# Conditioned two-layer trunk: convolution block, retention block, two gated feed-forward networks

A Trainium2 kernel in Tile, and a series of changes to it. Each change is traced through the code, then its result is given.

The kernel runs 256 main tokens and 256 context tokens through a convolution layer and a gated feed-forward layer. It then runs the main tokens through a four-head retention layer and a second feed-forward layer. Most matrix products are three TensorE matmuls on high and low halves, made for the weights by `split_hi` and `split_lo`, with sums in the PSUM tiles of `acc`. The depthwise convolution is a loop over eight channel chunks whose taps are shared between TensorE, VectorE, and a ScalarE and GpSimd pair, with many instructions held in code order by `pin`. Conditioning vectors in `mods` come from `ada_block` on TensorE and from `ada_rows` on VectorE, filled in between other work. Each tag has a fixed number of slots, and tracked dependencies between the writers and readers of each tile order the engines.

## The inputs

The reference program's inputs, by name, type and shape:

~~~text
x: float32 [1, 256, 1024]
c: float32 [1, 1024]
ctx: float32 [1, 256, 1024]
c_ctx: float32 [1024]
ada_w: float32 [2, 1024, 6144]
ada_b: float32 [2, 6144]
norm_mix: float32 [2, 1024]
norm_ffn: float32 [2, 1024]
conv_w1: float32 [1, 1024, 2048]
conv_b1: float32 [1, 2048]
conv_dw: float32 [1, 31, 1024]
conv_dw_b: float32 [1, 1024]
conv_norm: float32 [1, 1024]
conv_w2: float32 [1, 1024, 1024]
ret_w_in: float32 [1, 1024, 6144]
ret_decay_f: float32 [1, 4]
ret_decay_b: float32 [1, 4]
ret_w_out: float32 [1, 2048, 1024]
att_w_qkv: float32 [0, 1024, 1536]
att_q_norm: float32 [0, 64]
att_k_norm: float32 [0, 64]
att_sink: float32 [0, 16]
att_w_o: float32 [0, 1024, 1024]
ffn_w_gu: float32 [2, 1024, 5632]
ffn_w_down: float32 [2, 2816, 1024]
~~~

## The kernel

This version passes the check below.

~~~python
from contextlib import ExitStack
import numpy as np
import concourse.bass as bass
from concourse import mybir
from concourse._compat import with_exitstack
F32 = mybir.dt.float32
F32R = mybir.dt.float32r
I32 = mybir.dt.int32
AF = mybir.ActivationFunctionType
ALU = mybir.AluOpType
PSUM = bass.MemoryType.PSUM
P = 128
D = 1024
KC = D // P
TOK = 256
TAPS = 31
PAD = TAPS // 2
HID = 2816
HC = HID // P
HEADS = 4
DK = 256
DV = 512
EPS = 1e-6
CST_W = 292
_SM = {}
_o = 0
for _n, _w in (("cT", 256), ("ab", 96), ("ng", 32), ("b1", 16), ("dw", KC * TAPS), ("dwb", 8),
               ("cn", 8), ("dec", 8)):
    _SM[_n] = (_o, _o + _w)
    _o += _w
SMALL_W = _o
ADA_PAIRS = [(f, 8 + f) for f in range(8)]
ADA_PAIRS += [(16 + 2 * i, 17 + 2 * i) for i in range(4)]
ADA_PAIRS += [(24 + f, 32 + f) for f in range(8)]
K_PAIRS = 2
GROUPS = [0, 3, 3, 3, 3, 3, 5, 5]
POOL = [7, 7, 7, 7, 7, 7, 6, 5]
MAXG = 5
LATE = (5, 6, 7)
GLU_DVE = (7,)
FIRST = 18
CUT = 7
LO_DVE = (2, 3, 4, 5, 6, 7)
MEAN_AT = 4
Z4 = 1
WSPLIT = 4
K4 = 5
YW = TOK + 2 * PAD
FILL = [0, 0, 0, 0, 0, 0, 2, 2]
T2 = 5
@with_exitstack
def trunk_kernel(ctx: ExitStack, tc, x_in, ctx_in, cond, small, consts, rope, dist, ada, adat,
                 w1a, w1b, dwd, w2, gu0, dn0, dn0l, wqk, wv, wg, wo, gu1, dn1, out):
    nc = tc.nc
    cp = ctx.enter_context(tc.tile_pool(name="cp", bufs=1))
    wp = ctx.enter_context(tc.tile_pool(name="wp", bufs=3))
    pA = ctx.enter_context(tc.tile_pool(name="pA", bufs=1))
    sp = ctx.enter_context(tc.tile_pool(name="sp", bufs=2))
    ps = ctx.enter_context(tc.tile_pool(name="ps", bufs=1, space=PSUM))
    pss = ExitStack()
    psa = pss.enter_context(tc.tile_pool(name="psa", bufs=1, space=PSUM))
    acc_pool = [psa, 4]
    def acc(name):
        return acc_pool[0].tile([P, 512], F32, tag="acc", name=name, bufs=acc_pool[1])
    def aux(name):
        return ps.tile([P, 512], F32, tag="aux", name=name, bufs=2)
    one = cp.tile([P, 1], F32, name="one")
    nc.gpsimd.memset(one, 1.0)
    tabl = cp.tile([P, 1], F32, name="tabl")
    nc.scalar.activation(tabl, one, AF.Silu)
    sm = cp.tile([P, SMALL_W], F32, name="sm")
    nc.scalar.dma_start(sm, small)
    cst = cp.tile([P, CST_W], F32, name="cst")
    nc.scalar.dma_start(cst, consts)
    ident = cst[:, 0:128]
    sel = cst[:, 128:130]
    neg_mean0 = cst[:, 130:258]
    mean32 = cst[:, 258:290]
    sel2 = cst[:, 290:292]
    def smc(n):
        a, b = _SM[n]
        return sm[:, a:b]
    res = cp.tile([P, 4, D], F32, name="res")
    def load_tokens(src, t0):
        for t in range(2):
            nc.sync.dma_start(res[:, t0 + t, :], src[t * P:(t + 1) * P, :])
    load_tokens(x_in, 0)
    mods = [cp.tile([P, 48, 2], F32, name=f"mods{l}") for l in range(2)]
    modA = [[cp.tile([P, KC, 2], F32, name=f"modA{l}{j}") for j in range(2)] for l in range(2)]
    ab = smc("ab").rearrange("p (l c) -> p l c", l=2)
    ng = smc("ng").rearrange("p (l c) -> p l c", l=4)
    csil = cp.tile([P, KC, 32], F32, name="csil")
    nc.scalar.activation(csil.rearrange("p k c -> p (k c)"), smc("cT"), AF.Silu)
    pin = tc.keep_in_program_order
    def load(src, n=2048, name="w", also=lambda i: None):
        raw = wp.tile([P, 2048], F32, tag="raw", name="raw_" + name)
        also(nc.sync.dma_start(raw[:, :n], src))
        return raw
    def split_hi(raw, n, name, also=lambda i: None):
        out_ = []
        for c in range(0, n, 1024):
            m = min(1024, n - c)
            hi = wp.tile([P, 1024], F32R, tag="wh", name="wh_" + name, bufs=WSPLIT)
            lo = wp.tile([P, 1024], F32R, tag="wl", name="wl_" + name, bufs=WSPLIT)
            also(nc.scalar.activation(hi[:, :m], raw[:, c:c + m], AF.Copy))
            out_.append((hi, lo))
        return out_
    def split_lo(raw, n, parts, eng=None, also=lambda i: None):
        for i, (hi, lo) in enumerate(parts):
            c = 1024 * i
            m = min(1024, n - c)
            also((eng or nc.vector).tensor_tensor(lo[:, :m], raw[:, c:c + m], hi[:, :m].bitcast(F32), op=ALU.subtract))
    def weights(src, n=2048, name="w", also=lambda i: None):
        raw = load(src, n, name)
        parts = split_hi(raw, n, name, also)
        split_lo(raw, n, parts, None, also)
        return parts
    def kview(ws, width):
        per_ = 1024 // width
        def at(k, c=slice(0, None)):
            w = ws[k // per_]
            o = (k % per_) * width
            stop = width if c.stop is None else c.stop
            return w[0][:, o + c.start:o + stop], w[1][:, o + c.start:o + stop]
        return at
    def mm3(o, a, b, first, last, also=lambda i: None):
        also(nc.tensor.matmul(o, a[0], b[0], start=first, stop=False))
        also(nc.tensor.matmul(o, a[0], b[1], start=False, stop=False))
        also(nc.tensor.matmul(o, a[1], b[0], start=False, stop=last))
    def rsqrt(a, y, shape):
        i1 = sp.tile(shape, I32, tag="rs_i", name="rs_i")
        nh = sp.tile(shape, F32, tag="rs_h", name="rs_h")
        tt = sp.tile(shape, F32, tag="rs_t", name="rs_t")
        nc.vector.tensor_scalar(i1, a.bitcast(I32), 1, None, op0=ALU.arith_shift_right)
        nc.vector.tensor_scalar(y.bitcast(I32), i1, -1.0, 1597463007.0, op0=ALU.mult, op1=ALU.add)
        nc.vector.tensor_scalar(nh, a, -0.5, None, op0=ALU.mult)
        for _ in range(3):
            nc.vector.tensor_tensor(tt, y, y, op=ALU.mult)
            nc.vector.tensor_tensor(tt, tt, nh, op=ALU.mult)
            nc.vector.scalar_tensor_tensor(y, tt, 1.5, y, op0=ALU.add, op1=ALU.mult)
    ada_k4 = [False]
    def ada_load(i):
        if ada_k4[0] and i % 2:
            raw = [sp.tile([P, 1024], F32, tag="k4", name=f"raw_ada{i}", bufs=K4) for _ in range(2)]
            for hf in range(2):
                nc.sync.dma_start(raw[hf], ada[i, :, 1024 * hf:1024 * hf + 1024])
        else:
            r = load(ada[i], name=f"ada{i}")
            raw = [r[:, 0:1024], r[:, 1024:2048]]
        return [r.rearrange("p (k c) -> p k c", c=256) for r in raw]
    def ada_block(i, raw=None):
        raw = ada_load(i) if raw is None else raw
        pa = aux(f"ada{i}")
        for k in range(KC):
            j = k % 4
            nc.tensor.matmul(pa[32 * j:32 * j + 32, 0:256], csil[:, k, :], raw[k // 4][:, j, :],
                             start=(k < 4), stop=(k >= 4))
        sb = sp.tile([P, 256], F32, tag="adasb", name="adasb")
        nc.scalar.activation(sb, pa[:, 0:256], AF.Copy)
        for h in range(2):
            nc.tensor.matmul(pa[:, 256 + 2 * h:258 + 2 * h], sb[:, 128 * h:128 * h + 128], sel,
                             start=True, stop=True)
        for h in range(2):
            c = ADA_PAIRS[i][h]
            nc.scalar.activation(mods[0][:, c, :], pa[:, 256 + 2 * h:258 + 2 * h], AF.Identity,
                                 bias=ab[:, 0, c:c + 1])
    def mod_scale(l, j, f0=0, f1=KC):
        c = 8 if j == 0 else 32
        g = ng[:, 2 * l + j, f0:f1].unsqueeze(2).to_broadcast([P, f1 - f0, 2])
        nc.vector.scalar_tensor_tensor(modA[l][j][:, f0:f1, :], mods[l][:, c + f0:c + f1, :], 1.0, g,
                                       op0=ALU.add, op1=ALU.mult)
    def mod_AB(l, j, f, s):
        c = (0 if j == 0 else 24) + f
        return modA[l][j][:, f, s:s + 1], mods[l][:, c, s:s + 1]
    dr = ctx.enter_context(tc.tile_pool(name="dr", bufs=1, space=bass.MemoryType.DRAM))
    gate_rows = {}
    def gate_to_rows(l, j):
        c = 16 if j == 0 else 40
        pt = aux(f"gr{l}{j}")
        cs = sp.tile([P, 2, KC], F32, tag="gcs", name="gcs")
        nc.scalar.activation(cs, mods[l][:, c:c + KC, :].rearrange("p c s -> p s c"), AF.Copy)
        nc.tensor.transpose(pt[0:16, 0:P], cs.rearrange("p s c -> p (s c)"), ident)
        sb = sp.tile([16, P], F32, tag="grow", name="grow")
        nc.scalar.activation(sb, pt[0:16, 0:P], AF.Copy)
        d = dr.tile([2, D], F32, name=f"grd{l}{j}")
        nc.sync.dma_start(d.rearrange("s (c p) -> (s c) p", p=P), sb)
        gate_rows[l, j] = d
    def gate_bc(l, j, s):
        g = sp.tile([P, D], F32, tag="k4", name=f"gate{l}{j}{s}", bufs=K4)
        nc.sync.dma_start(g, gate_rows[l, j][s:s + 1, :].to_broadcast([P, D]))
        return g
    def normed(tiles, xt=None):
        n = len(tiles)
        outs = [xt[:, i, :] if xt is not None else sp.tile([P, D], F32, tag="k4", name="xn", bufs=K4)
                for i in range(n)]
        ss = sp.tile([P, n], F32, tag="ss", name="ss")
        for i, t in enumerate(tiles):
            nc.scalar.activation(outs[i], res[:, t, :], AF.Square, accum_out=ss[:, i:i + 1])
        a = sp.tile([P, n], F32, tag="rs_a", name="rs_a")
        rstd = sp.tile([P, n], F32, tag="rstd", name="rstd")
        nc.vector.tensor_scalar(a, ss, 1.0 / D, EPS, op0=ALU.mult, op1=ALU.add)
        rsqrt(a, rstd, [P, n])
        for i, t in enumerate(tiles):
            nc.vector.tensor_scalar(outs[i], res[:, t, :], rstd[:, i:i + 1], None, op0=ALU.mult)
        return outs
    def new_act(pool, name):
        return (pool.tile([P, KC, 512], F32R, tag="ah", name="ah_" + name),
                pool.tile([P, KC, 512], F32R, tag="al", name="al_" + name))
    def t2(name):
        return sp.tile([P, 512], F32, tag="t2", name=name, bufs=T2)
    def split_to(hi, lo, t):
        nc.vector.tensor_copy(hi, t)
        nc.vector.tensor_tensor(lo, t, hi.bitcast(F32), op=ALU.subtract)
    def norm(l, j, s, tiles, h, c0):
        xs = normed(tiles)
        w = P * len(tiles)
        fb = 512 // w
        for f0 in range(0, KC, fb):
            pt = aux(f"tr{l}{j}{s}").rearrange("p (f t) -> p f t", f=fb)
            for fi in range(fb):
                for i, xn in enumerate(xs):
                    nc.tensor.transpose(pt[:, fi, P * i:P * i + P], xn[:, P * (f0 + fi):P * (f0 + fi + 1)], ident)
            t = t2("tmod").rearrange("p (f t) -> p f t", f=fb)
            for fi in range(fb):
                A, B = mod_AB(l, j, f0 + fi, s)
                nc.scalar.activation(t[:, fi, :], pt[:, fi, :], AF.Identity, scale=A, bias=B)
            split_to(h[0][:, f0:f0 + fb, c0:c0 + w], h[1][:, f0:f0 + fb, c0:c0 + w], t)
    def residual(t, n, pacc, gate):
        tmp = t2("rtmp")
        sl = slice(512 * n, 512 * n + 512)
        nc.vector.tensor_tensor(tmp, pacc, gate[:, sl], op=ALU.mult)
        nc.vector.tensor_tensor(res[:, t, sl], res[:, t, sl], tmp, op=ALU.add)
    cvs = ExitStack()
    cv = cvs.enter_context(tc.tile_pool(name="cv", bufs=1))
    h = new_act(pA, "h0")
    load_tokens(ctx_in, 2)
    ada0 = ada_load(0)
    xn4 = cv.tile([P, 4, D], F32, tag="big", name="xn4")
    xs = normed([0, 1], xn4[:, 0:2, :]) + normed([2, 3], xn4[:, 2:4, :])
    b1 = smc("b1")
    dw = smc("dw").rearrange("p (c t) -> p c t", c=KC)
    dwb = smc("dwb")
    cn = smc("cn")
    pa0 = [(acc(f"a{p}"), acc(f"g{p}")) for p in range(K_PAIRS)]
    for f in range(KC):
        ada_block(f, ada0 if f == 0 else None)
        mod_scale(0, 0, f, f + 1)
        pt = aux("tr_start")
        for i in range(4):
            nc.tensor.transpose(pt[:, P * i:P * i + P], xs[i][:, P * f:P * f + P], ident)
        t = t2("tmod")
        for s in range(2):
            A, B = mod_AB(0, 0, f, s)
            nc.scalar.activation(t[:, TOK * s:TOK * s + TOK], pt[:, TOK * s:TOK * s + TOK], AF.Identity,
                                 scale=A, bias=B)
        split_to(h[0][:, f, :], h[1][:, f, :], t)
        wh, wl = weights(w1a[f], n=256 * K_PAIRS, name=f"w1a{f}")[0]
        for p in range(K_PAIRS):
            for g in range(2):
                c = slice(256 * p + 128 * g, 256 * p + 128 * g + 128)
                mm3(pa0[p][g], (wh[:, c], wl[:, c]), (h[0][:, f, :], h[1][:, f, :]), f == 0, f == KC - 1)
    yc = cv.tile([P, KC, 512], F32, tag="big", name="yc")
    def glu_gate(ch, pg):
        sg = cv.tile([P, 512], F32, tag="sg", name="sg", bufs=1)
        pin(nc.scalar.activation(sg, pg, AF.Sigmoid, bias=b1[:, KC + ch:KC + ch + 1]))
        return sg.rearrange("p (s t) -> p s t", s=2)
    def glu(ch, pa, sg):
        y = cv.tile([P, 2, YW], F32, tag="y", name="y", bufs=4)
        nc.gpsimd.memset(y[:, :, 0:PAD], 0.0)
        nc.gpsimd.memset(y[:, :, PAD + TOK:], 0.0)
        yv = y[:, :, PAD:PAD + TOK]
        av = pa.rearrange("p (s t) -> p s t", s=2)
        if ch in GLU_DVE:
            pin(nc.vector.scalar_tensor_tensor(yv, av, b1[:, ch:ch + 1], sg, op0=ALU.add, op1=ALU.mult))
        else:
            pin(nc.scalar.activation(yv, av, AF.Identity, bias=b1[:, ch:ch + 1]))
            pin(nc.gpsimd.tensor_tensor(yv, yv, sg, op=ALU.mult))
        return y
    def shifted(ch, y):
        yd = dr.tile([4, 32, 2 * YW], F32, name=f"yd{ch}")
        nc.sync.dma_start(yd.rearrange("q c t -> (q c) t"), y.rearrange("p s t -> p (s t)"))
        n = GROUPS[ch]
        dg = cv.tile([P, MAXG, 4, 32], F32, tag="dg", name="dg", bufs=2)
        nc.sync.dma_start(dg[:, :n], dwd[:, ch, :n])
        z4 = cv.tile([P, 4, 2 * YW], F32, tag="z4", name="z4", bufs=Z4)
        w = 2 * YW - 3
        for s in range(4):
            nc.sync.dma_start(z4[32 * s:32 * s + 32, :, 0:w], yd[:, :, s:s + w].rearrange("q c t -> c q t"))
        return z4, dg
    def dwconv_pe(ch, zd):
        cb = psa.tile([P, 512], F32, tag="cv", name=f"cv{ch}", bufs=2)
        n = GROUPS[ch]
        for g in range(n):
            z4, dg = zd
            for q in range(4):
                m = z4[:, q, :].rearrange("p (s t) -> p s t", s=2)[:, :, 4 * g:4 * g + TOK]
                pin(nc.tensor.matmul(cb[32 * q:32 * q + 32, :], dg[:, g, q, :], m,
                                     start=(g == 0), stop=(g == n - 1)))
        return cb
    def tap(ch, y, j):
        return y[:, :, j:j + TOK], dw[:, ch, j:j + 1]
    def dwconv_pool(ch, y, negm0):
        pacc = cv.tile([P, 2, TOK], F32, tag="pacc", name="pacc", bufs=3)
        a, w = tap(ch, y, TAPS - 1)
        pin(nc.scalar.activation(pacc, a, AF.Identity, scale=w, bias=dwb[:, ch:ch + 1]))
        for j in range(TAPS - POOL[ch], TAPS - 1):
            a, w = tap(ch, y, j)
            pr = cv.tile([P, 2, TOK], F32, tag="pr", name="pr", bufs=3)
            pin(nc.scalar.activation(pr, a, AF.Copy, scale=w))
            pin(nc.gpsimd.tensor_tensor(pacc, pacc, pr, op=ALU.add))
        if negm0 is not None:
            pin(nc.gpsimd.tensor_tensor(pacc, pacc, negm0.rearrange("p (s t) -> p s t", s=2), op=ALU.add))
        return pacc
    def dwconv_dve(ch, y, pacc, cb, j0=0, j1=TAPS):
        late = ch in LATE
        dst = lacc[ch] if late else cb
        cacc = dst.rearrange("p (s t) -> p s t", s=2)
        b = 4 * GROUPS[ch]
        e = TAPS - POOL[ch]
        for j in range(max(b, j0), min(e, j1)):
            a, w = tap(ch, y, j)
            if j == b and (late or b == 0):
                pin(nc.vector.tensor_scalar(cacc, a, w, None, op0=ALU.mult))
            else:
                pin(nc.vector.scalar_tensor_tensor(cacc, a, w, cacc, op0=ALU.mult, op1=ALU.add))
        if j1 >= e:
            o = yc[:, ch, :].rearrange("p (s t) -> p s t", s=2)
            pin(nc.vector.tensor_tensor(o, pacc, cacc, op=ALU.add))
            if late:
                pin(nc.vector.tensor_tensor(o, o, cb.rearrange("p (s t) -> p s t", s=2), op=ALU.add))
    ada_k4[0] = True
    todo = list(range(8, 20))
    def fill(n):
        for _ in range(min(n, len(todo))):
            ada_block(todo.pop(0))
    pst = aux("stats")
    sqs = {}
    def square(ch):
        sqs[ch] = cv.tile([P, 512], F32, tag="sq", name="sq", bufs=4)
        pin(nc.scalar.activation(sqs[ch], yc[:, ch, :], AF.Square))
    def stats(ch):
        for i, src in enumerate((yc[:, ch, :], sqs.pop(ch))):
            q = 2 * (ch % 2) + i
            pin(nc.tensor.matmul(pst[32 * q:32 * q + 32, :], mean32, src, start=(ch < 2), stop=(ch >= KC - 2)))
    ys, zs4, cbs = {}, {}, {}
    def pair_half(ch, g, dst, w):
        c = slice(128 * g, 128 * g + 128)
        for k in range(KC):
            mm3(dst, w(k, c), (h[0][:, k, :], h[1][:, k, :]), k == 0, k == KC - 1, pin)
    def provisional_mean():
        pm = aux("mean0")
        pin(nc.tensor.matmul(pm, neg_mean0, yc[:, 0, :], start=True, stop=True))
        negm0 = cv.tile([P, 512], F32, name="negm0")
        pin(nc.scalar.activation(negm0, pm, AF.Copy))
        return negm0
    def centre(c):
        pin(nc.gpsimd.tensor_tensor(yc[:, c, :], yc[:, c, :], negm0, op=ALU.add))
    w2w = [None, None]
    def load_w2(n, eng=None, also=lambda i: None):
        raws = [load(w2[n, i], name=f"w2_{n}{i}") for i in range(2)]
        parts = [split_hi(raws[i], 2048, f"w2_{n}{i}", also) for i in range(2)]
        for i in range(2):
            split_lo(raws[i], 2048, parts[i], eng, also)
        w2w[n] = kview(parts[0] + parts[1], 512)
    w1w = {}
    def w1_hi(ch):
        raw = load(w1b[ch - K_PAIRS], name=f"w1b{ch}")
        w1w[ch] = (raw, split_hi(raw, 2048, f"w1b{ch}", pin))
    def w1_lo(ch):
        raw, parts = w1w[ch]
        split_lo(raw, 2048, parts, nc.vector if ch in LO_DVE else nc.gpsimd, pin)
        w1w[ch] = kview(parts, 256)
    paccs = {}
    negm0 = None
    lacc = {}
    sgs = [glu_gate(p, pa0[p][1]) if p == 0 else None for p in range(K_PAIRS)]
    for step in range(KC + 2):
        c = step - 2
        if step < KC:
            if step < K_PAIRS:
                pa, pg = pa0[step]
                sg = sgs[step] or glu_gate(step, pg)
            else:
                pa, pg = acc(f"a{step}"), acc(f"g{step}")
                pair_half(step, 1, pg, w1w[step])
                sg = glu_gate(step, pg)
        if c >= 0:
            cbs[c] = dwconv_pe(c, zs4.pop(c))
            if step > KC:
                stats(4)
                stats(5)
        if K_PAIRS <= step < KC:
            pair_half(step, 0, pa, w1w.pop(step))
        if step == MEAN_AT:
            negm0 = provisional_mean()
        if MEAN_AT + 1 < step < KC:
            stats(2 * (step - MEAN_AT - 2))
            stats(2 * (step - MEAN_AT - 2) + 1)
        if step == KC - 1:
            cut = 4 * GROUPS[c] + CUT
            lacc[c] = acc(f"lacc{c}")
            dwconv_dve(c, ys[c], None, cbs[c], 0, cut)
        if step < KC:
            ys[step] = glu(step, pa, sg)
            zs4[step] = shifted(step, ys[step]) if GROUPS[step] else None
            if step == KC - 1:
                pin(nc.scalar.activation(tabl, one, AF.Silu))
        if c in LATE and c not in lacc:
            lacc[c] = acc(f"lacc{c}")
        nxt = step + 2 if K_PAIRS <= step + 2 < KC else None
        if nxt:
            w1_hi(nxt)
        if 0 <= step - 1 < KC:
            paccs[step - 1] = dwconv_pool(step - 1, ys[step - 1], negm0)
        if c == 0:
            dwconv_dve(c, ys[c], paccs[c], cbs[c], 0, FIRST)
            w1_lo(nxt)
            dwconv_dve(c, ys.pop(c), paccs.pop(c), cbs.pop(c), FIRST)
        elif c > 0:
            dwconv_dve(c, ys.pop(c), paccs.pop(c), cbs.pop(c), cut if step == KC - 1 else 0)
        if c and nxt:
            w1_lo(nxt)
        if step == MEAN_AT + 1:
            for i in range(MEAN_AT - 1):
                centre(i)
        if MEAN_AT < step < KC:
            i = 2 * (step - MEAN_AT - 1)
            square(i)
            if step < KC - 1:
                square(i + 1)
        if step >= KC:
            if step > KC:
                load_w2(0, nc.gpsimd, pin)
            square(step - 3)
            if step > KC:
                square(KC - 1)
        if c >= 0:
            fill(FILL[c])
    for i in range(6, KC):
        stats(i)
    gate_to_rows(0, 0)
    srow = t2("srow")
    nc.scalar.activation(srow, pst, AF.Copy)
    ptk = aux("stats_t")
    for t in range(4):
        nc.tensor.matmul(ptk[:, 2 * t:2 * t + 2], srow[:, P * t:P * t + P], sel2, start=True, stop=True)
    pmd = aux("mean_bc")
    for q in range(4):
        nc.tensor.matmul(pmd[32 * q:32 * q + 32, :], sel2[:, 0:1].to_broadcast([P, 32]), srow, start=True, stop=True)
    mb = cv.tile([P, 512], F32, tag="sq", name="mb", bufs=4)
    nc.scalar.activation(mb, pmd, AF.Copy)
    for ch in range(KC):
        nc.gpsimd.tensor_tensor(yc[:, ch, :], yc[:, ch, :], mb, op=ALU.subtract)
    st = cv.tile([P, 4, 2], F32, name="st")
    nc.vector.tensor_copy(st.rearrange("p t i -> p (t i)"), ptk[:, 0:8])
    md, vv = st[:, :, 0], st[:, :, 1]
    def token_row(cols, name):
        pb = aux(name)
        for t in range(4):
            for q in range(4):
                nc.tensor.matmul(pb[32 * q:32 * q + 32, P * t:P * t + P], cols[:, t:t + 1].to_broadcast([P, 32]), ident,
                                 start=True, stop=True)
        return pb
    mq = cv.tile([P, 4], F32, name="mq")
    va = cv.tile([P, 4], F32, name="va")
    rn = cv.tile([P, 4], F32, name="rn")
    nc.vector.tensor_tensor(mq, md, md, op=ALU.mult)
    nc.vector.scalar_tensor_tensor(va, vv, EPS, mq, op0=ALU.add, op1=ALU.subtract)
    rsqrt(va, rn, [P, 4])
    prs = token_row(rn, "rstd_bc")
    z = new_act(pA, "z")
    for ch in range(KC):
        zt = t2("zt")
        nc.vector.tensor_tensor(zt, yc[:, ch, :], prs, op=ALU.mult)
        zs = t2("zs")
        nc.scalar.activation(zs, zt, AF.Silu, scale=cn[:, ch:ch + 1])
        split_to(z[0][:, ch, :], z[1][:, ch, :], zs)
    ada_k4[0] = False
    cvs.close()
    pss.close()
    acc_pool[:] = [ctx.enter_context(tc.tile_pool(name="psb", bufs=1, space=PSUM)), 6]
    pB = ctx.enter_context(tc.tile_pool(name="pB", bufs=1))
    fill(len(todo))
    mod_scale(0, 1)
    gates = [gate_bc(0, 0, 0), gate_bc(0, 0, 1)]
    ads = ExitStack()
    ad = ads.enter_context(tc.tile_pool(name="ad", bufs=1))
    crow = ad.tile([P, 2, D], F32, name="crow")
    nc.scalar.dma_start(crow.rearrange("p s k -> p (s k)"), cond[0:1, :].to_broadcast([P, 2 * D]))
    nc.scalar.activation(crow, crow, AF.Silu)
    nc.gpsimd.memset(mods[1], 0.0)
    junk = ad.tile([P, D], F32, name="junk")
    def ada_rows(i):
        l, c0 = (0, 40 + 2 * i) if i < 4 else (1, 2 * (i - 4))
        raw = load(adat[i], name=f"adat{i}").rearrange("p (c k) -> p c k", c=2)
        both = l == 0 or c0 < 2 * KC
        for c in range(2):
            for s in range(2 if both else 1):
                nc.vector.scalar_tensor_tensor(junk, raw[:, c, :], 1.0, crow[:, s, :], op0=ALU.mult, op1=ALU.mult,
                                               accum_out=mods[l][:, c0 + c, s:s + 1])
        for s in range(2 if both else 1):
            m = mods[l][:, c0:c0 + 2, s]
            nc.vector.tensor_tensor(m, m, ab[:, l, c0:c0 + 2], op=ALU.add)
    adr = list(range(28))
    def fill_rows(n):
        for _ in range(min(n, len(adr))):
            ada_rows(adr.pop(0))
    for n in range(2):
        pw = [acc(f"w2_{n}{t}") for t in range(4)]
        if n:
            load_w2(n)
        w = w2w[n]
        order = ([(t, k) for k in range(KC) for t in range(4)] if n == 0
                 else [(t, k) for t in range(4) for k in range(KC)])
        for t, k in order:
            tk = slice(P * t, P * t + P)
            mm3(pw[t], (z[0][:, k, tk], z[1][:, k, tk]), w(k), k == 0, k == KC - 1)
            if k == KC - 1:
                residual(t, n, pw[t], gates[t // 2])
    h = new_act(pB, "h0f")
    norm(0, 1, 0, [0, 1], h, 0)
    norm(0, 1, 1, [2, 3], h, TOK)
    gates = None
    groups = [(0, 8), (8, 8), (16, 6)]
    for gi, (j0, gn) in enumerate(groups):
        hid = new_act(pA, f"hid{gi}")
        for j in range(j0, j0 + gn):
            w = kview(weights(gu0[j], name=f"gu0_{j}"), 256)
            pa, pb = acc(f"fa{j}"), acc(f"fb{j}")
            halves = [(0, 256), (256, 512)] if j < 2 else [(0, 512)]
            for c0, c1 in halves:
                for g, dst in enumerate((pa, pb)):
                    c = slice(128 * g, 128 * g + 128)
                    for k in range(KC):
                        mm3(dst[:, c0:c1], w(k, c), (h[0][:, k, c0:c1], h[1][:, k, c0:c1]),
                            k == 0, k == KC - 1)
            sa = t2("sa")
            nc.scalar.activation(sa, pa, AF.Silu)
            t = t2("hidt")
            nc.vector.tensor_tensor(t, sa, pb, op=ALU.mult)
            split_to(hid[0][:, j - j0, :], hid[1][:, j - j0, :], t)
            fill_rows(-(-len(adr) // max(1, 20 - j)))
        if gates is None:
            gate_to_rows(0, 1)
            gates = [gate_bc(0, 1, 0), gate_bc(0, 1, 1)]
        last = gi == len(groups) - 1
        if not last:
            for n in range(2):
                pw = [acc(f"dn{gi}{n}{t}") for t in range(4)]
                for kh in range(2):
                    w = kview(weights(dn0[4 * gi + 2 * n + kh], name=f"dn0_{gi}{n}{kh}"), 512)
                    for t in range(4):
                        tk = slice(P * t, P * t + P)
                        for k in range(4):
                            kk = 4 * kh + k
                            mm3(pw[t], (hid[0][:, kk, tk], hid[1][:, kk, tk]), w(k), kk == 0, kk == gn - 1)
                for t in range(4):
                    residual(t, n, pw[t], gates[t // 2])
        else:
            for n in range(2):
                pw = [acc(f"dnl{n}{t}") for t in range(4)]
                w = kview(sum((weights(dn0l[n, i], n=1024, name=f"dn0_l{n}{i}") for i in range(3)), []), 512)
                order = ([(t, k) for k in range(gn) for t in range(4)] if n == 0
                         else [(t, k) for t in range(4) for k in range(gn)])
                for t, k in order:
                    tk = slice(P * t, P * t + P)
                    mm3(pw[t], (hid[0][:, k, tk], hid[1][:, k, tk]), w(k), k == 0, k == gn - 1)
                    if k == gn - 1:
                        residual(t, n, pw[t], gates[t // 2])
    assert not adr
    ads.close()
    mod_scale(1, 0)
    h = new_act(pB, "h1")
    norm(1, 0, 0, [0, 1], h, 0)
    norm(1, 0, 1, [2, 3], h, TOK)
    mod_scale(1, 1)
    gate_to_rows(1, 0)
    gate_to_rows(1, 1)
    rp = res[:, 2:4, :].rearrange("p a (b c) -> p a b c", b=2)
    nc.scalar.dma_start(rp, rope)
    rt = ctx.enter_context(tc.tile_pool(name="rt", bufs=1))
    Wd = pA.tile([P, HEADS, 4, TOK], F32, tag="al", name="Wd")
    dec = smc("dec")
    lg = rt.tile([P, 8], F32, name="lg")
    def decay_tables():
        dt = rt.tile([P, 4, 512], F32, tag="vh", name="dist")
        nc.scalar.dma_start(dt, dist)
        t8 = [rt.tile([P, 8], F32, name=f"t8_{i}") for i in range(4)]
        nc.vector.tensor_scalar(t8[0], dec, 0.0, None, op0=ALU.min)
        nc.vector.scalar_tensor_tensor(t8[1], t8[0], 2.0, dec, op0=ALU.mult, op1=ALU.subtract)
        nc.scalar.activation(t8[1], t8[1], AF.Exp)
        nc.vector.tensor_scalar(t8[2], t8[1], 2.0, None, op0=ALU.add)
        nc.vector.reciprocal(t8[2], t8[2])
        nc.vector.tensor_tensor(t8[1], t8[1], t8[2], op=ALU.mult)
        nc.vector.tensor_tensor(t8[2], t8[1], t8[1], op=ALU.mult)
        nc.vector.tensor_scalar(t8[3], t8[2], 1.0 / 19, 1.0 / 17, op0=ALU.mult, op1=ALU.add)
        for q in range(15, 0, -2):
            nc.vector.tensor_tensor(t8[3], t8[3], t8[2], op=ALU.mult)
            nc.vector.tensor_scalar(t8[3], t8[3], 1.0 / q, None, op0=ALU.add)
        nc.vector.tensor_tensor(t8[3], t8[3], t8[1], op=ALU.mult)
        nc.vector.scalar_tensor_tensor(lg, t8[3], -2.0, t8[0], op0=ALU.mult, op1=ALU.add)
        for hd in range(HEADS):
            f, b = lg[:, hd:hd + 1], lg[:, 4 + hd:5 + hd]
            wx = Wd[:, hd, 0:2, :].rearrange("p m c -> p (m c)")
            wc = Wd[:, hd, 2:4, :].rearrange("p m c -> p (m c)")
            e = t2("e")
            nc.vector.tensor_scalar(e, dt[:, 0, :], f, None, op0=ALU.mult)
            nc.vector.scalar_tensor_tensor(e, dt[:, 1, :], b, e, op0=ALU.mult, op1=ALU.add)
            nc.scalar.activation(wx, e, AF.Exp)
            for m in range(2):
                dg = Wd[:, hd, m, P * m:P * m + P]
                nc.vector.tensor_tensor(dg, dg, ident, op=ALU.add)
            nc.scalar.activation(wc, dt[:, 2, :], AF.Exp, scale=f)
            e = t2("e")
            nc.scalar.activation(e, dt[:, 3, :], AF.Exp, scale=b)
            nc.vector.tensor_tensor(wc, wc, e, op=ALU.add)
    decay_tables()
    def hs(k, t):
        tk = slice(P * t, P * t + P)
        return (h[0][:, k, tk], h[1][:, k, tk])
    def proj(src, name, dsts):
        for kh in range(2):
            w = kview(weights(src[kh], name=f"{name}{kh}"), 512)
            for t, dst, c in dsts:
                for k in range(4):
                    kk = 4 * kh + k
                    mm3(dst, hs(kk, t), w(k, c), kk == 0, kk == KC - 1)
    oT = None
    gate = None
    for hd in range(HEADS):
        pq = [acc(f"qk{hd}{t}") for t in range(2)]
        pk = [acc(f"kc{hd}{t}") for t in range(2)]
        allc, kc_ = slice(0, 512), slice(256, 512)
        proj(wqk[hd], f"qk{hd}", [(0, pq[0], allc), (1, pq[1], allc), (2, pk[0][:, 0:256], kc_), (3, pk[1][:, 0:256], kc_)])
        qn = sp.tile([P, 2, 512], F32, tag="k4", name="qn", bufs=K4)
        kn = t2("kn").rearrange("p (t c) -> p t c", t=2)
        for t in range(2):
            u = t2("ru")
            v5 = pq[t].rearrange("p (b r i) -> p b r i", b=4, r=2)
            u5 = u.rearrange("p (b r i) -> p b r i", b=4, r=2)
            s5 = rp[:, t, 1, :].rearrange("p (b r i) -> p b r i", b=4, r=2)
            for r in range(2):
                nc.vector.tensor_tensor(u5[:, :, r, :], v5[:, :, 1 - r, :], s5[:, :, r, :], op=ALU.mult)
            nc.vector.tensor_tensor(qn[:, t, :], pq[t], rp[:, t, 0, :], op=ALU.mult)
            nc.gpsimd.tensor_tensor(qn[:, t, :], qn[:, t, :], u, op=ALU.add)
        for t in range(2):
            nc.scalar.activation(kn[:, t, :], pk[t][:, 0:256], AF.Copy, scale=DK ** -0.5)
        pv_ = [acc(f"v{hd}{t}") for t in range(4)]
        proj(wv[hd], f"v{hd}", [(t, pv_[t], allc) for t in range(4)])
        vh_ = rt.tile([P, 4, DV], F32R, tag="vh", name="vh")
        vl_ = rt.tile([P, 4, DV], F32R, tag="vl", name="vl")
        for t in range(4):
            nc.scalar.activation(vh_[:, t, :], pv_[t], AF.Copy)
            nc.vector.tensor_tensor(vl_[:, t, :], pv_[t], vh_[:, t, :].bitcast(F32), op=ALU.subtract)
        qT = [rt.tile([P, 2, TOK], F32R, tag=f"qT{i}", name="qT") for i in range(2)]
        kT = [rt.tile([P, 2, 2, TOK], F32R, tag=f"kT{i}", name="kT") for i in range(2)]
        for which in range(3):
            pt = aux(f"qkT{hd}{which}").rearrange("p (d t) -> p d t", d=2)
            for t in range(2):
                for d in range(2):
                    src = kn[:, t, P * d:P * d + P] if which == 2 else \
                        qn[:, t, 256 * which + P * d:256 * which + P * d + P]
                    nc.tensor.transpose(pt[:, d, P * t:P * t + P], src, ident)
            dst = qT if which == 0 else [a[:, which - 1, :, :] for a in kT]
            nc.scalar.activation(dst[0], pt, AF.Copy)
            nc.vector.tensor_tensor(dst[1], pt, dst[0].bitcast(F32), op=ALU.subtract)
        Ph = sp.tile([P, 4, TOK], F32R, tag="k4", name="Ph", bufs=K4)
        Pl = sp.tile([P, 4, TOK], F32R, tag="k4", name="Pl", bufs=K4)
        for s in range(2):
            psc = aux(f"sc{hd}{s}").rearrange("p (m c) -> p m c", m=2)
            for m in range(2):
                mk = slice(P * m, P * m + P)
                for d in range(2):
                    mm3(psc[:, m, :], (kT[0][:, s, d, mk], kT[1][:, s, d, mk]), (qT[0][:, d, :], qT[1][:, d, :]),
                        d == 0, d == 1)
            pt_ = t2("pdec").rearrange("p (m c) -> p m c", m=2)
            nc.vector.tensor_tensor(pt_, psc, Wd[:, hd, 2 * s:2 * s + 2, :], op=ALU.mult)
            split_to(Ph[:, 2 * s:2 * s + 2, :], Pl[:, 2 * s:2 * s + 2, :], pt_)
        pg_ = [acc(f"g{hd}{t}") for t in range(2)]
        proj(wg[hd], f"g{hd}", [(t, pg_[t], allc) for t in range(2)])
        sg_ = sp.tile([P, 2, DV], F32, tag="k4", name="sgt", bufs=K4)
        for t in range(2):
            nc.scalar.activation(sg_[:, t, :], pg_[t], AF.Silu)
        if hd % 2 == 0:
            o4 = pA.tile([P, KC, 512], F32R, tag="ah", name="oT").rearrange("p k (b t) -> p b k t", b=2)
            oT = [o4[:, 0], o4[:, 1]]
        po = [acc(f"o{hd}{t}") for t in range(2)]
        ss = sp.tile([P, 2], F32, tag="ss", name="ss")
        for t in range(2):
            tk = slice(P * t, P * t + P)
            for m in range(4):
                mm3(po[t], (Ph[:, m, tk], Pl[:, m, tk]), (vh_[:, m, :], vl_[:, m, :]), m == 0, m == 3)
            nc.scalar.activation(t2("junk"), po[t], AF.Square, accum_out=ss[:, t:t + 1])
        a2 = sp.tile([P, 2], F32, tag="rs_a", name="rs_a")
        rstd = sp.tile([P, 2], F32, tag="rstd", name="rstd")
        nc.vector.tensor_scalar(a2, ss, 1.0 / DV, EPS, op0=ALU.mult, op1=ALU.add)
        rsqrt(a2, rstd, [P, 2])
        ro = sg_
        for t in range(2):
            nc.vector.scalar_tensor_tensor(ro[:, t, :], po[t], rstd[:, t:t + 1], sg_[:, t, :],
                                           op0=ALU.mult, op1=ALU.mult)
        for c2 in range(2):
            pt = aux(f"oT{hd}{c2}").rearrange("p (d t) -> p d t", d=2)
            for d in range(2):
                for t in range(2):
                    c = P * (2 * c2 + d)
                    nc.tensor.transpose(pt[:, d, P * t:P * t + P], ro[:, t, c:c + P], ident)
            k0 = 4 * (hd % 2) + 2 * c2
            nc.scalar.activation(oT[0][:, k0:k0 + 2, :], pt, AF.Copy)
            nc.vector.tensor_tensor(oT[1][:, k0:k0 + 2, :], pt, oT[0][:, k0:k0 + 2, :].bitcast(F32), op=ALU.subtract)
        if hd % 2 == 1:
            if gate is None:
                gate = gate_bc(1, 0, 0)
            for n in range(2):
                pw = [acc(f"wo{hd}{n}{t}") for t in range(2)]
                w = kview(weights(wo[hd // 2, n, 0], name=f"wo{hd}{n}0") +
                          weights(wo[hd // 2, n, 1], name=f"wo{hd}{n}1"), 512)
                for t in range(2):
                    tk = slice(P * t, P * t + P)
                    for k in range(8):
                        mm3(pw[t], (oT[0][:, k, tk], oT[1][:, k, tk]), w(k), k == 0, k == 7)
                    residual(t, n, pw[t], gate)
    h = new_act(pB, "h1f")
    for t in range(2):
        norm(1, 1, 0, [t], h, P * t)
    gate = gate_bc(1, 1, 0)
    py = [[acc(f"y{t}{n}") for n in range(2)] for t in range(2)]
    NB = HC // 2
    hids = {}
    def up(j):
        h4 = rt.tile([P, 2, 2, TOK], F32R, tag=f"kT{j % 2}", name="hidT")
        hid = [h4[:, 0], h4[:, 1]]
        w = kview(weights(gu1[j, 0], name=f"gu1_{j}0") + weights(gu1[j, 1], name=f"gu1_{j}1"), 512)
        pt = aux(f"hT{j}").rearrange("p (d t) -> p d t", d=2)
        for t in range(2):
            pu = acc(f"u{j}{t}")
            for kk in range(KC):
                mm3(pu, hs(kk, t), w(kk), kk == 0, kk == KC - 1)
            sa = t2("sa1")[:, 0:256]
            nc.scalar.activation(sa, pu[:, 0:256], AF.Silu)
            hn = t2("hn")[:, 0:256]
            nc.vector.tensor_tensor(hn, sa, pu[:, 256:512], op=ALU.mult)
            for d in range(2):
                nc.tensor.transpose(pt[:, d, P * t:P * t + P], hn[:, P * d:P * d + P], ident)
        nc.scalar.activation(hid[0], pt, AF.Copy)
        nc.vector.tensor_tensor(hid[1], pt, hid[0].bitcast(F32), op=ALU.subtract)
        hids[j] = hid
    def down(j):
        hid = hids.pop(j)
        w = kview(weights(dn1[j], name=f"dn1_{j}"), 1024)
        for t in range(2):
            tk = slice(P * t, P * t + P)
            for n in range(2):
                c = slice(512 * n, 512 * n + 512)
                for k in range(2):
                    mm3(py[t][n], (hid[0][:, k, tk], hid[1][:, k, tk]), w(k, c),
                        j == 0 and k == 0, j == NB - 1 and k == 1)
    for j in range(NB):
        up(j)
        if j:
            down(j - 1)
    down(NB - 1)
    for t in range(2):
        for n in range(2):
            residual(t, n, py[t][n], gate)
            nc.sync.dma_start(out[P * t:P * t + P, 512 * n:512 * n + 512], res[:, t, 512 * n:512 * n + 512])
_OUTS = [((TOK, D), "float32")]
def _blk(w, kc, cols):
    return np.ascontiguousarray(w.reshape(kc, P, cols).transpose(1, 0, 2)).reshape(P, kc * cols)
def _chunks_t(v):
    a = v.reshape(v.shape[:-1] + (v.shape[-1] // P, P))
    return np.moveaxis(a, -1, 0)
def _shape_constants():
    cst = np.zeros((P, CST_W), np.float32)
    cst[:, 0:128] = np.eye(P, dtype=np.float32)
    for j in range(4):
        for c in range(2):
            cst[32 * j + c, 128 + c] = 1.0
    cst[:, 130:258] = -1.0 / P
    cst[:, 258] = 1.0 / D
    for j in range(4):
        cst[32 * j, 290 + j % 2] = 1.0
    t = np.arange(TOK)
    rows = (t // 64).astype(np.float32)
    cols = (t % 64).astype(np.float32)
    inv = (np.float32(10000.0) ** (-np.arange(64, dtype=np.float32) / np.float32(64))).astype(np.float32)
    ar = (rows[:, None] * inv).astype(np.float64)
    ac = (cols[:, None] * inv).astype(np.float64)
    CC = np.concatenate([np.cos(ar), np.cos(ar), np.cos(ac), np.cos(ac)], 1)
    SS = np.concatenate([-np.sin(ar), np.sin(ar), -np.sin(ac), np.sin(ac)], 1)
    sc = DK ** -0.5
    tab = np.stack([np.concatenate([CC, CC * sc], 1), np.concatenate([SS, SS * sc], 1)], 0)
    rope = np.ascontiguousarray(tab.reshape(2, 2, P, 512).transpose(2, 1, 0, 3)).astype(np.float32)
    m = np.arange(TOK)[:, None].astype(np.float32)
    c = np.arange(TOK)[None, :].astype(np.float32)
    ds = np.stack([np.maximum(c - m, 0), np.maximum(m - c, 0), c + TOK - m, TOK - c + m], 0)
    dist = np.ascontiguousarray(ds.reshape(4, 2, P, TOK).transpose(2, 0, 1, 3)).reshape(P, 4, 512)
    return cst, rope, dist.astype(np.float32)
def kernel(**inputs):
    import concourse.bacc as _bacc
    import concourse.tile as _tile
    from concourse.bass_utils import run_bass_kernel_spmd as _run
    i = {k: np.asarray(v) for k, v in inputs.items()}
    f32 = np.float32
    cT = np.zeros((P, KC, 32), f32)
    cT[:, :, 0] = i["c"].reshape(KC, P).T
    cT[:, :, 1] = i["c_ctx"].reshape(KC, P).T
    small = np.zeros((P, SMALL_W), f32)
    def put(n, a):
        s, e = _SM[n]
        small[:, s:e] = a.reshape(P, e - s)
    put("cT", cT)
    put("ab", _chunks_t(i["ada_b"]))
    ng = np.stack([i["norm_mix"][0], i["norm_ffn"][0], i["norm_mix"][1], i["norm_ffn"][1]], 0)
    put("ng", _chunks_t(ng))
    put("b1", _chunks_t(i["conv_b1"][0]))
    put("dw", np.ascontiguousarray(_chunks_t(i["conv_dw"][0]).transpose(0, 2, 1)))
    put("dwb", _chunks_t(i["conv_dw_b"][0]))
    put("cn", _chunks_t(i["conv_norm"][0]))
    put("dec", np.broadcast_to(np.concatenate([i["ret_decay_f"][0], i["ret_decay_b"][0]])[None, :], (P, 8)))
    aw = i["ada_w"][0].reshape(KC, P, 48, P)
    order = np.array(ADA_PAIRS).reshape(-1)
    ada = np.ascontiguousarray(aw[:, :, order, :].reshape(KC, P, 20, 256).transpose(2, 1, 0, 3))
    ada = ada.reshape(20, P, 2048)
    at = np.concatenate([i["ada_w"][0][:, 40 * P:], i["ada_w"][1]], 1)
    adat = np.ascontiguousarray(at.reshape(D, 28, 2, P).transpose(1, 3, 2, 0)).reshape(28, P, 2048)
    cond = np.concatenate([i["c"].reshape(-1), i["c_ctx"].reshape(-1)])[None, :]
    w1 = i["conv_w1"][0].reshape(KC, P, 2, KC, P)
    w1a = np.ascontiguousarray(w1[:, :, :, :K_PAIRS].transpose(0, 1, 3, 2, 4)).reshape(KC, P, 256 * K_PAIRS)
    w1b = np.ascontiguousarray(w1[:, :, :, K_PAIRS:].transpose(3, 1, 0, 2, 4)).reshape(KC - K_PAIRS, P, 2048)
    dwd = np.zeros((4, 32, KC, MAXG, 4, 32), f32)
    dwt = i["conv_dw"][0][:4 * MAXG].reshape(MAXG, 4, KC, 4, 32)
    for c in range(32):
        dwd[:, c, :, :, :, c] = dwt[:, :, :, :, c].transpose(1, 2, 0, 3)
    dwd = dwd.reshape(P, KC, MAXG, 4, 32)
    def nblk(w, kb, n):
        K, N = w.shape
        a = w.reshape(K // (P * kb), kb, P, N // n, n).transpose(3, 0, 2, 1, 4)
        return np.ascontiguousarray(a).reshape(N // n, K // (P * kb), P, kb * n)
    w2 = nblk(i["conv_w2"][0], 4, 512)
    gu = i["ffn_w_gu"]
    g0 = gu[0].reshape(KC, P, 2, HC, P).transpose(3, 1, 0, 2, 4)
    gu0 = np.ascontiguousarray(g0).reshape(HC, P, 2048)
    dn = i["ffn_w_down"]
    parts = [nblk(dn[0][1024 * g:1024 * g + 1024], 4, 512).reshape(4, P, 2048) for g in range(2)]
    dn0 = np.concatenate(parts, 0)
    dn0l = nblk(dn[0][2048:2816], 2, 512)
    wi = i["ret_w_in"][0]
    q = wi[:, 0:1024].reshape(D, HEADS, 1, 256)
    k = wi[:, 1024:2048].reshape(D, HEADS, 1, 256)
    wqk = nblk(np.concatenate([q, k], 2).reshape(D, 2048), 4, 512)
    wv = nblk(wi[:, 2048:4096], 4, 512)
    wg = nblk(wi[:, 4096:6144], 4, 512)
    wo = np.stack([nblk(i["ret_w_out"][0][1024 * a:1024 * a + 1024], 4, 512) for a in range(2)], 0)
    g1 = gu[1].reshape(D, 2, HC // 2, 256).transpose(0, 2, 1, 3).reshape(D, 2 * HID)
    gu1 = nblk(g1, 4, 512)
    dn1 = nblk(dn[1], 2, 1024).reshape(HC // 2, P, 2048)
    cst, rope, dist = _shape_constants()
    vals = dict(x=i["x"][0], ctx=i["ctx"][0], cond=cond, small=small, consts=cst, rope=rope, dist=dist, ada=ada, adat=adat,
                w1a=w1a, w1b=w1b, dwd=dwd, w2=w2, gu0=gu0, dn0=dn0, dn0l=dn0l, wqk=wqk, wv=wv, wg=wg, wo=wo, gu1=gu1, dn1=dn1)
    nc = _bacc.Bacc("TRN2", target_bir_lowering=False, num_devices=1)
    arrays, args = {}, []
    for name, a in vals.items():
        a = np.ascontiguousarray(a)
        arrays[f"in_{name}_dram"] = a
        args.append(nc.dram_tensor(f"in_{name}_dram", a.shape, mybir.dt.from_np(a.dtype), kind="ExternalInput").ap())
    for j, (shape, dtype) in enumerate(_OUTS):
        dt = mybir.dt.from_np(np.dtype(dtype))
        args.append(nc.dram_tensor(f"out_{j}_dram", shape, dt, kind="ExternalOutput").ap())
    with _tile.TileContext(nc, schedule_with_timeline_sim=True) as tc:
        trunk_kernel(tc, *args)
    r = _run(nc, [arrays], core_ids=[0])
    return r.results[0]["out_0_dram"].reshape(1, TOK, D)
~~~

## The check

Each version is built for the chip and then run in the instruction-level simulator with its race detector on. The run must end, and the outputs must be finite and agree with the reference within bounds. A version can fail by a data race (a PSUM bank conflict among them), a semaphore race, a deadlock, NaN or inf, wrong values, a read of memory that it has not written, or a refusal by the build. The simulator fills memory that was never written with NaN and refuses most reads of bytes that still belong to an earlier tile. Tile gives a tile its slot at its first write; tiles of one tag take their slots in the order in which the code first writes them, while other ready work may be reordered; a deadlock over slots is found when the kernel is built.

## Change 1, to the kernel above

~~~diff
--- before.py
+++ after.py
@@ -457,9 +457,8 @@
     def token_row(cols, name):
         pb = aux(name)
         for t in range(4):
-            for q in range(4):
-                nc.tensor.matmul(pb[32 * q:32 * q + 32, P * t:P * t + P], cols[:, t:t + 1].to_broadcast([P, 32]), ident,
-                                 start=True, stop=True)
+            nc.tensor.matmul(pb[:, P * t:P * t + P], cols[:, t:t + 1].to_broadcast([P, P]), ident,
+                             start=True, stop=True)
         return pb
     mq = cv.tile([P, 4], F32, name="mq")
     va = cv.tile([P, 4], F32, name="va")
~~~

In `token_row`, the four 32-partition matmuls per token tile become one matmul that broadcasts `cols[:, t:t + 1]` to 128 columns and writes all partitions of `pb`. Two things are to be checked: whether every partition of `pb` receives the same values as before, and whether each `start=True` matmul leaves the columns of `pb` written for earlier `t` intact.

`cols[:, t:t + 1].to_broadcast([P, P])` is the stationary operand, so row m of the output is the sum over k of `cols[k, t]` times `ident[k, n]`. `ident` is the 128 by 128 identity, so each row m from 0 to 127 holds `cols[n, t]` in column n. The removed lines formed the same sum for rows 32q to 32q + 31, with q from 0 to 3. One matmul with 128 output rows covers those four ranges, so every partition of `pb` receives the same values.

`pb` has 512 fp32 columns, which is 2 KiB or one bank. The four matmuls write columns 0-127, 128-255, 256-383 and 384-511. The Trainium skill's page "PSUM — Partial Sum Buffer" says that a first matmul clears written-bits over the bank in the quadrants it writes, and no data. The matmul for t = 3 therefore changes no value in the other 384 columns. Each column has one writer, nothing accumulates into it later, and the reader `nc.vector.tensor_tensor(zt, yc[:, ch, :], prs, op=ALU.mult)` depends on all four writes.

Verdict: it passes the check.

Result: the version passed the check.

## Change 2, on top of change 1

~~~diff
--- before.py
+++ after.py
@@ -46,7 +46,7 @@
 WSPLIT = 4
 K4 = 5
 YW = TOK + 2 * PAD
-FILL = [0, 0, 0, 0, 0, 0, 2, 2]
+FILL = [0, 0, 0, 0, 0, 0, 3, 0]
 T2 = 5
 @with_exitstack
 def trunk_kernel(ctx: ExitStack, tc, x_in, ctx_in, cond, small, consts, rope, dist, ada, adat,
@@ -305,7 +305,7 @@
         pin(nc.scalar.activation(pacc, a, AF.Identity, scale=w, bias=dwb[:, ch:ch + 1]))
         for j in range(TAPS - POOL[ch], TAPS - 1):
             a, w = tap(ch, y, j)
-            pr = cv.tile([P, 2, TOK], F32, tag="pr", name="pr", bufs=3)
+            pr = cv.tile([P, 2, TOK], F32, tag="pr", name="pr", bufs=2)
             pin(nc.scalar.activation(pr, a, AF.Copy, scale=w))
             pin(nc.gpsimd.tensor_tensor(pacc, pacc, pr, op=ALU.add))
         if negm0 is not None:
@@ -336,7 +336,7 @@
     pst = aux("stats")
     sqs = {}
     def square(ch):
-        sqs[ch] = cv.tile([P, 512], F32, tag="sq", name="sq", bufs=4)
+        sqs[ch] = cv.tile([P, 512], F32, tag="sq", name="sq", bufs=2)
         pin(nc.scalar.activation(sqs[ch], yc[:, ch, :], AF.Square))
     def stats(ch):
         for i, src in enumerate((yc[:, ch, :], sqs.pop(ch))):
@@ -350,7 +350,7 @@
     def provisional_mean():
         pm = aux("mean0")
         pin(nc.tensor.matmul(pm, neg_mean0, yc[:, 0, :], start=True, stop=True))
-        negm0 = cv.tile([P, 512], F32, name="negm0")
+        negm0 = t2("negm0")
         pin(nc.scalar.activation(negm0, pm, AF.Copy))
         return negm0
     def centre(c):
@@ -438,7 +438,6 @@
             fill(FILL[c])
     for i in range(6, KC):
         stats(i)
-    gate_to_rows(0, 0)
     srow = t2("srow")
     nc.scalar.activation(srow, pst, AF.Copy)
     ptk = aux("stats_t")
@@ -447,7 +446,7 @@
     pmd = aux("mean_bc")
     for q in range(4):
         nc.tensor.matmul(pmd[32 * q:32 * q + 32, :], sel2[:, 0:1].to_broadcast([P, 32]), srow, start=True, stop=True)
-    mb = cv.tile([P, 512], F32, tag="sq", name="mb", bufs=4)
+    mb = cv.tile([P, 512], F32, tag="sq", name="mb", bufs=2)
     nc.scalar.activation(mb, pmd, AF.Copy)
     for ch in range(KC):
         nc.gpsimd.tensor_tensor(yc[:, ch, :], yc[:, ch, :], mb, op=ALU.subtract)
@@ -479,6 +478,8 @@
     pss.close()
     acc_pool[:] = [ctx.enter_context(tc.tile_pool(name="psb", bufs=1, space=PSUM)), 6]
     pB = ctx.enter_context(tc.tile_pool(name="pB", bufs=1))
+    fill(todo.index(12) if 12 in todo else 0)
+    gate_to_rows(0, 0)
     fill(len(todo))
     mod_scale(0, 1)
     gates = [gate_bc(0, 0, 0), gate_bc(0, 0, 1)]
@@ -495,11 +496,11 @@
         both = l == 0 or c0 < 2 * KC
         for c in range(2):
             for s in range(2 if both else 1):
-                nc.vector.scalar_tensor_tensor(junk, raw[:, c, :], 1.0, crow[:, s, :], op0=ALU.mult, op1=ALU.mult,
-                                               accum_out=mods[l][:, c0 + c, s:s + 1])
+                pin(nc.vector.scalar_tensor_tensor(junk, raw[:, c, :], 1.0, crow[:, s, :], op0=ALU.mult, op1=ALU.mult,
+                                                   accum_out=mods[l][:, c0 + c, s:s + 1]))
         for s in range(2 if both else 1):
             m = mods[l][:, c0:c0 + 2, s]
-            nc.vector.tensor_tensor(m, m, ab[:, l, c0:c0 + 2], op=ALU.add)
+            pin(nc.vector.tensor_tensor(m, m, ab[:, l, c0:c0 + 2], op=ALU.add))
     adr = list(range(28))
     def fill_rows(n):
         for _ in range(min(n, len(adr))):
~~~

The change shrinks `pr` and `sq` to two buffers, takes `negm0` from `t2`, shifts `FILL`, moves `gate_to_rows(0, 0)` later and pins `ada_rows`. Two things are to be checked: whether `negm0`, `sq` and `pr` keep their slots until their last readers in program order, and whether `mods[0]` chunks 16 to 23 are all written before `gate_to_rows(0, 0)` reads them.

`negm0` is the ninth `t2` tile, and its last reader is `dwconv_pool` for channel 7 at step 8. The next `t2` tiles, `srow`, `zt` and `zs`, come after the loop, so five slots keep it. `sq` tiles 0 and 1 are written at step 5 and read at step 6, above the writes of 2 and 3. Those are read at step 7, above the write of 4; 5 follows at step 8. Step 9 reads both above 6 and 7, which `for i in range(6, KC)` reads before `mb`. Each `pr` is read on the line after its write. Two slots suffice for both tags, and each of their slot waits points to an earlier line, so no circle forms. The pins of `ada_rows` keep its VectorE instructions in code order, and each of these waits only for earlier lines.

`fill` at c = 6 runs blocks 8, 9 and 10, leaving `todo` at 11 to 19. `todo.index(12)` is then 1, so block 11 runs next. `ADA_PAIRS[8]` to `ADA_PAIRS[11]` name chunks 16 to 23. All eight are written above `gate_to_rows(0, 0)`, whose first activation depends on those writes.

Verdict: it passes the check.

Result: the version passed the check.

## Change 3, on top of change 2

~~~diff
--- before.py
+++ after.py
@@ -42,7 +42,7 @@
 CUT = 7
 LO_DVE = (2, 3, 4, 5, 6, 7)
 MEAN_AT = 4
-Z4 = 1
+Z4 = 2
 WSPLIT = 4
 K4 = 5
 YW = TOK + 2 * PAD
~~~

The change raises `Z4` from 1 to 2, giving the `z4` tag a second buffer. Two things are to be checked: whether the `cv` pool with two `z4` buffers fits in SBUF beside the other open pools, and whether each `z4` tile keeps its slot until the matmuls of `dwconv_pe` for its channel have read it.

The tags of `cv` take, in bytes per partition, `big` 16,384, `sg` 2,048, `y` 9,216 (four tiles of 2,288, each padded to a multiple of 32), `dg` 5,120, `z4` 2 × 9,152, `pacc` 6,144, `pr` 4,096, `sq` 4,096, and 128 for `st`, `mq`, `va` and `rn`. The sum is 65,536. The pools open beside it are `cp` 22,368, `wp` 57,344, `pA` 32,768 and `sp` 34,304, together 146,784. The Trainium skill's page "SBUF — State Buffer" gives about 208 KiB usable, which leaves about 66,000 bytes. The pool fits with about 500 bytes over.

`GROUPS[0]` is 0, so `z4` tiles exist for channels 1 to 7. The tile of channel ch is written by `shifted` at step ch and read by `dwconv_pe` at step ch + 2. With two slots, the tile that takes its place is that of channel ch + 2, also written at step ch + 2. In that step `cbs[c] = dwconv_pe(c, zs4.pop(c))` stands above `zs4[step] = shifted(step, ys[step])`. The four DMAs of the new tile wait for matmuls on an earlier line, so each tile keeps its slot until it is read, and no wait points forward.

Verdict: it passes the check.

Result: the version passed the check.

## Change 4, on top of change 2

~~~diff
--- before.py
+++ after.py
@@ -42,7 +42,7 @@
 CUT = 7
 LO_DVE = (2, 3, 4, 5, 6, 7)
 MEAN_AT = 4
-Z4 = 1
+Z4 = 2
 WSPLIT = 4
 K4 = 5
 YW = TOK + 2 * PAD
@@ -473,6 +473,7 @@
         zs = t2("zs")
         nc.scalar.activation(zs, zt, AF.Silu, scale=cn[:, ch:ch + 1])
         split_to(z[0][:, ch, :], z[1][:, ch, :], zs)
+    gate_to_rows(0, 0)
     ada_k4[0] = False
     cvs.close()
     pss.close()
~~~

The change gives `z4` a second buffer and adds a call of `gate_to_rows(0, 0)` after the `z` loop, keeping the later call. Two things are to be checked: whether the pools open beside `cv` still fit in SBUF with two `z4` buffers, and whether every `mods[0]` chunk that the added `gate_to_rows(0, 0)` reads has been written by an earlier `ada_block`.

The tags of `cv` take, in bytes per partition, `big` 16,384, `sg` 2,048, `y` 9,216, `dg` 5,120, `z4` 2 × 9,152, `pacc` 6,144, `pr` 4,096, `sq` 4,096, and 128 for four small tiles: 65,536. `cp`, `wp`, `pA` and `sp` hold 146,784 of the usable space of about 208 KiB, leaving about 66,000. The pools fit.

`FILL` is 3 at c = 6 and 0 at c = 7, so the loop runs `ada_block` for 8, 9 and 10, and `todo` then begins at 11. `ADA_PAIRS[8]` to `ADA_PAIRS[10]` write chunks 16 to 21 of `mods[0]`. The added call's first activation reads `mods[l][:, c:c + KC, :]` with c = 16, which is chunks 16 to 23. Chunks 22 and 23 belong to block 11, which runs only at `fill(todo.index(12) if 12 in todo else 0)`, further down. No memset covers `mods[0]`, so the activation reads bytes that were never written. The later call replaces `gate_rows[0, 0]` before `gate_bc` reads it, so a chip's output would not be harmed; the simulator's rule is what breaks.

Verdict: it reads memory that it has not written, or goes out of bounds.

Result: the version read memory that it had not written, or went out of bounds.

~~~text
RuntimeError: Attempt to read data for sbuf tensor mods0_84 (id: 11) accessed memory that's partially uninitialized
~~~

## Change 5, on top of change 1

~~~diff
--- before.py
+++ after.py
@@ -42,11 +42,11 @@
 CUT = 7
 LO_DVE = (2, 3, 4, 5, 6, 7)
 MEAN_AT = 4
-Z4 = 1
+Z4 = 2
 WSPLIT = 4
 K4 = 5
 YW = TOK + 2 * PAD
-FILL = [0, 0, 0, 0, 0, 0, 2, 2]
+FILL = [0, 0, 0, 0, 0, 0, 3, 0]
 T2 = 5
 @with_exitstack
 def trunk_kernel(ctx: ExitStack, tc, x_in, ctx_in, cond, small, consts, rope, dist, ada, adat,
@@ -336,7 +336,7 @@
     pst = aux("stats")
     sqs = {}
     def square(ch):
-        sqs[ch] = cv.tile([P, 512], F32, tag="sq", name="sq", bufs=4)
+        sqs[ch] = cv.tile([P, 512], F32, tag="sq", name="sq", bufs=2)
         pin(nc.scalar.activation(sqs[ch], yc[:, ch, :], AF.Square))
     def stats(ch):
         for i, src in enumerate((yc[:, ch, :], sqs.pop(ch))):
@@ -438,7 +438,6 @@
             fill(FILL[c])
     for i in range(6, KC):
         stats(i)
-    gate_to_rows(0, 0)
     srow = t2("srow")
     nc.scalar.activation(srow, pst, AF.Copy)
     ptk = aux("stats_t")
@@ -447,7 +446,7 @@
     pmd = aux("mean_bc")
     for q in range(4):
         nc.tensor.matmul(pmd[32 * q:32 * q + 32, :], sel2[:, 0:1].to_broadcast([P, 32]), srow, start=True, stop=True)
-    mb = cv.tile([P, 512], F32, tag="sq", name="mb", bufs=4)
+    mb = cv.tile([P, 512], F32, tag="sq", name="mb", bufs=2)
     nc.scalar.activation(mb, pmd, AF.Copy)
     for ch in range(KC):
         nc.gpsimd.tensor_tensor(yc[:, ch, :], yc[:, ch, :], mb, op=ALU.subtract)
@@ -474,6 +473,7 @@
         zs = t2("zs")
         nc.scalar.activation(zs, zt, AF.Silu, scale=cn[:, ch:ch + 1])
         split_to(z[0][:, ch, :], z[1][:, ch, :], zs)
+    gate_to_rows(0, 0)
     ada_k4[0] = False
     cvs.close()
     pss.close()
~~~

The change gives `z4` two buffers and `sq` two instead of four, sets the end of `FILL` to 3 and 0, and moves `gate_to_rows(0, 0)` after the `z` loop. Two things are to be checked: whether the `ada_block` calls made by then have written `mods[0]` chunks 16 to 23, and whether the resized `cv` pool fits in SBUF with the other open pools.

`FILL` gives 3 at c = 6 and 0 at c = 7, so blocks 8, 9 and 10 have run when the `z` loop ends. `ADA_PAIRS[8]` to `ADA_PAIRS[10]` write chunks 16 to 21 of `mods[0]`. `gate_to_rows(0, 0)` reads chunks 16 to 23, while block 11, which writes 22 and 23, runs in `fill(len(todo))` below. That is a read of unwritten memory, but it can occur only in a run.

The tags of `cv` take, in bytes per partition, `big` 16,384, `sg` 2,048, `y` 9,216, `dg` 5,120, `z4` 2 × 9,152, `pacc` 6,144, `pr` 6,144, `sq` 4,096, `negm0` 2,048 and 128 for four small tiles: 69,632. `cp` 22,368, `wp` 57,344, `pA` 32,768 and `sp` 34,304 are open beside it, 146,784 together. The Trainium skill's page "SBUF — State Buffer" gives about 208 KiB usable, so about 66,000 bytes remain. The second `z4` buffer adds 9,152 and the smaller `sq` returns 4,096, so `cv` exceeds the room by about 3,600. Pools are placed during the build, before any instruction runs, so this fault is met first.

Verdict: the build refuses it.

Result: the version was refused by the build.

~~~text
ValueError: Not enough space for pool "cv" with 68 kb per partition, max_allocated=0 in MemoryType.SB. There was 64.5 kb per partition left
  Pool allocated at kernel.py:234
  line 870, in kernel: trunk_kernel(tc, *args)
~~~

## Change 6, on top of change 2

~~~diff
--- before.py
+++ after.py
@@ -42,7 +42,7 @@
 CUT = 7
 LO_DVE = (2, 3, 4, 5, 6, 7)
 MEAN_AT = 4
-Z4 = 1
+Z4 = 2
 WSPLIT = 4
 K4 = 5
 YW = TOK + 2 * PAD
@@ -496,11 +496,11 @@
         both = l == 0 or c0 < 2 * KC
         for c in range(2):
             for s in range(2 if both else 1):
-                pin(nc.vector.scalar_tensor_tensor(junk, raw[:, c, :], 1.0, crow[:, s, :], op0=ALU.mult, op1=ALU.mult,
-                                                   accum_out=mods[l][:, c0 + c, s:s + 1]))
+                nc.vector.scalar_tensor_tensor(junk, raw[:, c, :], 1.0, crow[:, s, :], op0=ALU.mult, op1=ALU.mult,
+                                               accum_out=mods[l][:, c0 + c, s:s + 1])
         for s in range(2 if both else 1):
             m = mods[l][:, c0:c0 + 2, s]
-            pin(nc.vector.tensor_tensor(m, m, ab[:, l, c0:c0 + 2], op=ALU.add))
+            nc.vector.tensor_tensor(m, m, ab[:, l, c0:c0 + 2], op=ALU.add)
     adr = list(range(28))
     def fill_rows(n):
         for _ in range(min(n, len(adr))):
~~~

The change gives `z4` a second buffer and removes `pin` from the vector instructions of `ada_rows`. Two things are to be checked: whether the `cv` pool with two `z4` buffers fits in SBUF beside the other open pools, and whether the accesses of `junk`, `raw` and `mods` in `ada_rows` stay correctly ordered by their tracked dependencies alone.

The tags of `cv` take, in bytes per partition, `big` 16,384, `sg` 2,048, `y` 9,216, `dg` 5,120, `z4` 2 × 9,152, `pacc` 6,144, `pr` 4,096, `sq` 4,096, and 128 for four small tiles, in all 65,536. `cp`, `wp`, `pA` and `sp` hold 146,784 of the usable space of about 208 KiB and leave about 66,000. The pool fits.

Each `scalar_tensor_tensor` of `ada_rows` writes all of `junk`, and no line reads `junk`, so its only ordering is write after write on one tile, which is tracked. `raw` is a new tile per call: its reads depend on the DMA of `load`, and the next owner of its slot waits for those reads, which stand on earlier lines. `accum_out` writes one column of `mods[l]`, and the `tensor_tensor` on `m` reads and rewrites that column, so it follows both column writes. The `memset` of `mods[1]` and the `Silu` on `crow` are earlier accesses of the same tiles. Readers such as `gate_to_rows(0, 1)` depend on the rewritten columns. Every ordering that the values need is therefore a tracked access, and `pin` supplied none of them.

Verdict: it passes the check.

Result: the version passed the check.
